# A change to a kernel

A Trainium2 kernel in Tile. Each change is traced through the code before it is run; then its result is given, and at the end why.

## The inputs

From the reference program:

~~~python
D_MODEL = 1024
BATCH = 1
SEQ = 512
DEPTH = 2
CTX_LEN = 256
GRID_W = 64
N_EVEN = (DEPTH + 1) // 2
N_ODD = DEPTH // 2
EPS = 1e-6
M_HEADS = 4
M_HEAD_DIM = D_MODEL // M_HEADS
M_WIDTH = M_HEADS * M_HEAD_DIM
M_CHUNK = 128
M_CONV = 3
P_WINDOWS = (2, 4, 8, 16)
P_GROUPS = len(P_WINDOWS)
P_GROUP_DIM = D_MODEL // P_GROUPS
P_WIDTH = P_GROUPS * P_GROUP_DIM
AB_WIDTH = M_WIDTH + P_WIDTH
N_GATE = 4 * M_HEADS
GATE_OFF = 5 * M_WIDTH + 2 * P_WIDTH
AB_IN = GATE_OFF + N_GATE
A_HEADS = 16
A_KV_HEADS = 4
A_GROUP = A_HEADS // A_KV_HEADS
A_HEAD_DIM = D_MODEL // A_HEADS
A_WIDTH = A_HEADS * A_HEAD_DIM
A_KV_WIDTH = A_KV_HEADS * A_HEAD_DIM
A_WINDOW = 128
A_BLOCK = 128
A_BAND = A_BLOCK + 2 * A_WINDOW
ROPE_BASE = 10000.0
C_IN = 2 * A_WIDTH + 2 * A_KV_WIDTH
kernel_name = 'hybrid_mlstm_pool_swa_diffusion_trunk'
f32 = jnp.float32
_drawn_inputs = setup_inputs
def setup_inputs(seed: int = 0) -> dict:
    key = jax.random.key(seed)
    ks = jax.random.split(key, 20)
    nrm = lambda k, shape, s: jax.random.normal(k, shape, f32) * s
    kg = jax.random.split(ks[9], 2)
    i_bias = nrm(kg[0], (N_EVEN, 2, M_HEADS), 0.1)
    f_bias = jnp.linspace(3.0, 6.0, M_HEADS, dtype=f32) + nrm(kg[1], (N_EVEN, 2, M_HEADS), 0.1)
    return {
        'x': nrm(ks[0], (BATCH, SEQ, D_MODEL), 1.0),
        'c': nrm(ks[1], (BATCH, D_MODEL), 1.0),
        'ctx': nrm(ks[2], (BATCH, CTX_LEN, D_MODEL), 1.0),
        'c_ctx': nrm(ks[3], (D_MODEL,), 1.0),
        'w_mod': nrm(ks[4], (DEPTH, D_MODEL, 3 * D_MODEL), 0.5 * D_MODEL ** -0.5),
        'b_mod': nrm(ks[5], (DEPTH, 3 * D_MODEL), 0.01),
        'g_pre': 1.0 + nrm(ks[6], (DEPTH, D_MODEL), 0.02),
        'g_post': 1.0 + nrm(ks[7], (DEPTH, D_MODEL), 0.02),
        'ab_w_in': nrm(ks[8], (N_EVEN, D_MODEL, AB_IN), D_MODEL ** -0.5),
        'ab_b_gate': jnp.stack([i_bias, f_bias], axis=2).reshape(N_EVEN, N_GATE),
        'ab_conv': nrm(ks[10], (N_EVEN, M_CONV, 2 * M_WIDTH), M_CONV ** -0.5),
        'ab_mnorm': 1.0 + nrm(ks[11], (N_EVEN, M_WIDTH), 0.02),
        'ab_pool_w': nrm(ks[12], (N_EVEN, P_GROUPS, P_GROUP_DIM, P_GROUP_DIM), P_GROUP_DIM ** -0.5),
        'ab_pool_scale': 1.0 + nrm(ks[13], (N_EVEN, P_WIDTH), 0.02),
        'ab_w_out': nrm(ks[14], (N_EVEN, AB_WIDTH, D_MODEL), AB_WIDTH ** -0.5),
        'c_w_in': nrm(ks[15], (N_ODD, D_MODEL, C_IN), D_MODEL ** -0.5),
        'c_sink': nrm(ks[16], (N_ODD, A_HEADS), 1.0),
        'c_w_out': nrm(ks[17], (N_ODD, A_WIDTH, D_MODEL), A_WIDTH ** -0.5),
    }
def setup_inputs(seed=0):
    import zlib
    import numpy as np
    out = dict(_drawn_inputs(seed))
    spreads = {}
    factors = {'g_pre': 3.705, 'g_post': 7.055, 'ab_mnorm': 22.064, 'ab_pool_scale': 8.0, 'c_sink': 64.0}
    for name, (base, spread) in spreads.items():
        noise = np.random.default_rng([zlib.crc32(name.encode()), seed]).standard_normal(out[name].shape)
        drawn = base * np.exp(spread * noise) if base else spread * noise
        out[name] = __import__('jax').numpy.asarray(drawn.astype(out[name].dtype))
    for name, factor in factors.items():
        out[name] = (out[name] * factor).astype(out[name].dtype)
    return out
~~~

## The kernel

This version passes the check below. Parts that the changes do not touch are left out, as marked.

~~~python
from contextlib import ExitStack
import numpy as np
import concourse.bass as bass
import concourse.tile as tile
from concourse import mybir
from concourse.masks import make_identity
from concourse._compat import with_exitstack
F32 = mybir.dt.float32
F32R = mybir.dt.float32r
AF = mybir.ActivationFunctionType
ALU = mybir.AluOpType
AX = mybir.AxisListType
PSUM = bass.MemoryType.PSUM
DRAM = bass.MemoryType.DRAM
P = 128
D = 1024
KT = D // P
NX = 512
NC = 256
T = NX + NC
NT = T // P
H = 4
DH = 256
# ... lines 24 to 80 left out
WSB = 3
GG = (3.0, 1.0, 1.5, 2.0, 2.5)
VK = (8, 8, 8)
HF = 0
C1 = 0
F0 = 2
# ... lines 87 to 103 stand in the diff
KVH = 4
AD = 64
BIG_POS = 60.0
def f32(ap):
    return ap.bitcast(F32)
@with_exitstack
def tile_trunk(ctx: ExitStack, tc: tile.TileContext, x, c, ctx_in, c_ctx, w_mod, b_mod, g_pre, g_post,
# ... lines 111 to 113 left out
    V, S, G, PE, SY = nc.vector, nc.scalar, nc.gpsimd, nc.tensor, nc.sync
# ... lines 115 to 117 left out
    cst = ctx.enter_context(tc.tile_pool(name="cst", bufs=1))
    dram = ctx.enter_context(tc.tile_pool(name="dram", bufs=1, space=DRAM))
# ... lines 120 to 131 left out
    def split(src, hi, lo, hi_eng="a", lo_eng=None):
        if hi_eng == "a":
            S.copy(hi, src)
        elif hi_eng == "g":
            G.tensor_copy(hi, src)
        else:
            V.tensor_copy(hi, src)
        (lo_eng or V).tensor_tensor(lo, src, f32(hi), op=ALU.subtract)
    def ko(ins):
        tc.keep_in_program_order(ins)
    def rstd_from(ssq, n, width, pool, name):
        r = pool.tile([P, width], F32, tag="rs_" + name, name="rs_" + name)
        G.tensor_scalar(r, ssq, 1.0 / n, EPS, op0=ALU.mult, op1=ALU.add)
        r2 = pool.tile([P, width], F32, tag="rr_" + name, name="rr_" + name)
        G.tensor_tensor(r2, r, mhalf[:, 0:width], op=ALU.pow)
        return r2
    cv = cst.tile([P, 144], F32, name="cv")
    cs = cst.tile([P, 2, KT], F32, name="cs")
    A = [cst.tile([P, KT, 2], F32, name=f"A{l}") for l in range(2)]
    Bm = [cst.tile([P, KT, 2], F32, name=f"B{l}") for l in range(2)]
    b1 = [cst.tile([P, KT], F32, name=f"b1_{l}") for l in range(2)]
    mn4 = cst.tile([P, KT], F32, name="mn4")
    ps2 = cst.tile([P, KT], F32, name="ps2")
# ... lines 155 to 165 left out
    WG = 256 + NGATE
    KH = KT // 2
    ggd = [dram.tile([1, D], F32, name=f"ggd{i}") for i in range(3)]
    ysp = [dram.tile([P, T], F32, name=f"ysp{i}") for i in range(8)]
    yp_d = [dram.tile([P, 8, P], F32, name=f"yp{t}") for t in range(NT)]
    part_d = [dram.tile([P, D], F32, name=f"part{t}") for t in range(NT)]
    qk_d = {(n_, h): dram.tile([P, 2, T], F32, name=f"{n_}d{h}") for n_ in "qk" for h in range(H)}
# ... lines 173 to 179 stand in the diff
        return ps0.tile([P, 512], F32, tag=tag, name=nm)
    bias_d = gp.tile([P, NT, 2, H], F32, name="bias_d")
    bias_a = gp.tile([P, NT, 2, H], F32, name="bias_a")
    bias_f = gp.tile([P, NT, 2, H], F32, name="bias_f")
    em = gp.tile([P, NT, 2, H], F32, name="em")
    qv = gp.tile([P, NT, 2, H], F32, name="qv")
    msk = [gp.tile([P, P], F32, name=f"msk{d}") for d in range(2)]
    qdr = dram.tile([NT, 2, H, P], F32, name="qdr")
# ... lines 188 to 195 stand in the diff
    wp = wps.enter_context(tc.tile_pool(name="wp", bufs=6, side="right", reuse_waits="tile"))
    later = []
    def load_p(his, los, i, col0, nm):
        ws = wp.tile([P, 2, 256], F32, tag="ws", name=f"ws_{nm}{i}", bufs=WSB)
        hi = wp.tile([P, 2, WG], F32R, tag="whi", name=f"whi_{nm}{i}")
        lo = wp.tile([P, 2, WG], F32R, tag="wlo", name=f"wlo_{nm}{i}")
# ... lines 202 to 205 left out
    def split_next():
        ws, hi, lo = later.pop(0)
        ko(S.copy(hi, ws))
        ko(V.tensor_tensor(lo, ws, f32(hi), op=ALU.subtract))
# ... lines 210 to 213 left out
    def first_mm(kt, i, tiles=range(NT)):
        hx, ww = ((hhi, 0), (hhi, 1), (hlo, 0))[i]
# ... lines 216 to 220 left out
    with ExitStack() as st0:
        sp = st0.enter_context(tc.tile_pool(name="start", bufs=1, side="right", reuse_waits="tile"))
# ... lines 223 to 301 left out
            ssq = sp.tile([P, 1], F32, tag="ssq", name=f"ssq{t}", bufs=3)
# ... lines 303 to 322 left out
        scale, turned = [], []
# ... lines 324 to 407 left out
    sc_pool = dn.enter_context(tc.tile_pool(name="S", bufs=1, reuse_waits="tile"))
    Sc = [[sc_pool.tile([P, 4, HT], F32R, name=f"S{i}{s_}") for s_ in "hl"] for i in (1, 2, 3)]
    br = dn.enter_context(tc.tile_pool(name="br", bufs=AHEAD, reuse_waits="tile"))
# ... lines 411 to 452 left out
        hi = br.tile([P, 4, 256], F32R, tag="bh", name=f"bh{i}")
        lo = br.tile([P, 4, 256], F32R, tag="bl", name=f"bl{i}")
        S.copy(hi, s_)
        G.tensor_tensor(lo, s_, f32(hi), op=ALU.subtract)
# ... lines 457 to 490 left out
        acc = big(tag, f"v0{gi}").rearrange("p (t c) -> p t c", c=512)
# ... lines 492 to 500 left out
        vs2 = wp.tile([P, 2, DH], F32, tag="ws", name=f"vs0{gi}", bufs=WSB)
# ... lines 502 to 510 left out
            s_make(2)
            produce()
    s_make(3)
# ... lines 514 to 530 stand in the diff
        return evp.tile([P, 2, W_P], F32R, tag="w", name=nm, bufs=3)
    def pool_consts(g):
        SY.dma_start(ivt, inv_cnt[g:g + 1, :].to_broadcast([P, WU]))
# ... lines 534 to 536 left out
    def conv(kind, h, fl):
        ci = (0 if kind == "q" else 8) + 2 * h
        t_ = f32(wide(f"cv_{kind}{h}"))[:, :, 0:WU]
# ... lines 540 to 546 left out
    dd = {}
    def windows(g, up):
# ... lines 549 to 559 left out
        V.tensor_tensor(df, df, ivt.unsqueeze(1).to_broadcast([P, 2, WU]), op=ALU.mult)
# ... lines 561 to 563 left out
        G.tensor_tensor(dl, df, f32(dh), op=ALU.subtract)
        dd[g] = dh, dl
    def silu_flat(g, fl):
# ... lines 567 to 586 stand in the diff
        av = acc[:, 0:768].rearrange("p (t c) -> p t c", c=256)
        if add is not None:
            V.tensor_tensor(t_, av, add[:, 0:768].rearrange("p (t c) -> p t c", c=256), op=ALU.add)
# ... lines 590 to 596 stand in the diff
            g_ = f32(wide(f"rowg_{nm}"))[:, 0, 0:768].rearrange("p (t c) -> p t c", c=256)
            S.activation(g_, av, AF.Tanh, scale=0.5)
            V.scalar_tensor_tensor(t_, g_, 1.0, av, op0=ALU.add, op1=ALU.mult)
# ... lines 600 to 602 left out
    def stream():
        tx, ty = "X", "Y"
        for c_, pair in enumerate(PAIRS):
            (k1, h1), (k2, h2) = pair
            by_row = k1 in "voz"
            X, Y, Z = (None,) * 3
            if k1 == "g":
                pool_consts(h1)
            for p in range(7):
# ... lines 612 to 619 left out
                first, last = p in (0, 1, 3), p in (3, 5, 6)
                ah, al = AOPS[p]
                bh, bl = bops[7 * c_ + p]
# ... lines 623 to 628 stand in the diff
                                             start=(first and j != 1 and k == 0 and i == 0),
                                             stop=(last and k == 3 and i == 2), skip_group_check=True))
                            yield 0.36
# ... lines 632 to 640 left out
                av = acc[:, 0:768].rearrange("p (m c) -> p m c", c=HT) if by_row else col_view(acc)
                if p in (0, 1, 2):
                    kt_ = evp.tile([P, 2, HT], F32, tag=f"p{p}", name=f"p{p}_{c_}")
                    S.copy(kt_, av)
                    if p == 0:
                        p1 = kt_
                    elif p == 1:
# ... lines 648 to 654 stand in the diff
                    fl2 = lambda x_: x_.rearrange("p m c -> p (m c)")
                    if p == 3:
                        row_quad(k1, h1, 0, acc, fl2(p1), f"{c_}a")
# ... lines 658 to 676 left out
                elif p == 6:
                    S.copy(flat[0][:, :, X_A], av[:, :, 0:NX - HT])
                    S.copy(flat[0][:, :, X_B], av[:, :, NX - HT:HT])
                    if k1 == "q":
# ... lines 681 to 687 stand in the diff
    owed = [0.0]
    def run(us):
        owed[0] += us
# ... lines 691 to 699 left out
        G.affine_select(msk[d], msk[d], pattern=[[-1 if d == 0 else 1, P]], compare_op=ALU.is_ge, fill=NEG,
                        base=0, channel_multiplier=1 if d == 0 else -1)
    with ExitStack() as stg:
        gt = stg.enter_context(tc.tile_pool(name="gtmp", bufs=1, side="right", reuse_waits="tile"))
# ... lines 704 to 714 left out
        S.activation(nt_, nt_, AF.Ln, bias=one_c)
# ... lines 716 to 720 left out
        for w, src in enumerate((li, lf)):
# ... lines 722 to 764 left out
        V.tensor_tensor(bias_a, bt, mc, op=ALU.subtract)
        av = bias_a.rearrange("p (c e) d h -> p c e d h", e=2)
# ... lines 767 to 774 left out
        V.tensor_tensor(qv, qv, li, op=ALU.add)
# ... lines 776 to 783 left out
    with ExitStack() as stm:
        mp = stm.enter_context(tc.tile_pool(name="mp", bufs=2, side="right", reuse_waits="tile"))
# ... lines 786 to 833 left out
        side, begun = [], []
# ... lines 835 to 847 left out
    while run(10.0):
        pass
    while mixes:
# ... lines 851 to 894 stand in the diff
                if d == 1 and not odd:
                    segs.append(((t + 1) * P, (t + 2) * P, bias_d))
                if isx:
                    near = (t < 2) if d == 0 else (t >= 2)
                    if near:
                        segs.append((NX, T, bias_a))
                    else:
# ... lines 902 to 912 stand in the diff
            i = 0
            for m in range(2):
                for a_, b_ in ((0, 0), (0, 1), (1, 0)):
                    for a, e_ in (((0, NX), (NX, T)) if isx else ((NX, T),)):
# ... lines 917 to 944 stand in the diff
                turned[h, t] = (at.tile([P, NT, P], F32R, tag="sh", name=f"sh{h}{t}"),
                                at.tile([P, NT, P], F32R, tag="sl", name=f"sl{h}{t}"))
# ... lines 947 to 1083 stand in the diff
        for i in parts:
            ws = wp.tile([P, 2, 256], F32, tag="ws", name=f"ws_{nm}{i}", bufs=WS1)
            pl, sfx = (wp, "") if pool is None else (pool, f"{nm}{i}")
            hi = pl.tile([P, 2, 256], F32R, tag="whi" + sfx, name=f"whi_{nm}{i}")
            lo = pl.tile([P, 2, 256], F32R, tag="wlo" + sfx, name=f"wlo_{nm}{i}")
# ... lines 1089 to 1095 left out
    h1p = r1.enter_context(tc.tile_pool(name="h1p", bufs=1, reuse_waits="tile"))
    h1h = [h1p.tile([P, KT, P], F32R, name=f"h1h{t}") for t in range(4)]
    h1l = [h1p.tile([P, KT, P], F32R, name=f"h1l{t}") for t in range(4)]
    wp = r1.enter_context(tc.tile_pool(name="wp1", bufs=WR1, reuse_waits="tile"))
    r1c = ctx.enter_context(ExitStack())
    wkv = r1c.enter_context(tc.tile_pool(name="wkv", bufs=1, reuse_waits="tile"))
    h1cp = r1c.enter_context(tc.tile_pool(name="h1cp", bufs=1, reuse_waits="tile"))
# ... lines 1103 to 1105 left out
    fc = fcs.enter_context(tc.tile_pool(name="fc", bufs=1, reuse_waits="tile"))
    gg = [fc.tile([P, D], F32, name=f"gg{i}") for i in range(2)]
    fx = fcs.enter_context(tc.tile_pool(name="fx", bufs=2, reuse_waits="tile"))
# ... lines 1109 to 1113 left out
        ssq = fx.tile([P, 1], F32, tag="ssq", name=f"ssqo{t}")
        S.activation(junk, acc, AF.Square, accum_out=ssq)
        r = rstd_from(ssq, D, 1, fx, "f")
        V.scalar_tensor_tensor(junk, acc, r, gg[w_], op0=ALU.mult, op1=ALU.mult)
        V.tensor_tensor(xr, junk, xr, op=ALU.add)
# ... lines 1119 to 1121 left out
        ssq = fx.tile([P, 1], F32, tag="ssq", name=f"sq{t}")
        S.activation(jk, xr, AF.Square, accum_out=ssq)
# ... lines 1124 to 1146 left out
    with ExitStack() as sto:
        op_ = sto.enter_context(tc.tile_pool(name="op", bufs=2, side="right", reuse_waits="tile"))
        po = sto.enter_context(tc.tile_pool(name="po", bufs=3, space=PSUM, reuse_waits="tile"))
        src, fin = {}, {}
        for gi, tiles in enumerate(((0, 1, 2), (3, 4, 5))):
            ny = len(tiles) * P
            accs = [po.tile([P, D], F32, tag="po", name=f"po{t}") for t in tiles]
# ... lines 1154 to 1156 left out
                    ws = op_.tile([P, D], F32, tag="ows", name=f"ows{gi}{k}", bufs=2)
                    SY.dma_start(ws, w_out[0, k * P:(k + 1) * P, :])
                    ys = op_.tile([P, 384], F32, tag="oys", name=f"oys{gi}{k}")
                    SY.dma_start(ys[:, 0:ny], ysp[k][:, c0:c0 + ny])
                    whi = op_.tile([P, D], F32R, tag="owh", name=f"owh{gi}{k}")
                    wlo = op_.tile([P, D], F32R, tag="owl", name=f"owl{gi}{k}")
                    yhi = op_.tile([P, 384], F32R, tag="oyh", name=f"oyh{gi}{k}")
# ... lines 1164 to 1191 left out
    with ExitStack() as sta:
        ap = sta.enter_context(tc.tile_pool(name="ap", bufs=2, side="right", reuse_waits="tile"))
        psM = sta.enter_context(tc.tile_pool(name="psM", bufs=1, space=PSUM, reuse_waits="tile"))
        psf = sta.enter_context(ExitStack())
        psF = psf.enter_context(tc.tile_pool(name="psF", bufs=1, space=PSUM, reuse_waits="tile"))
# ... lines 1197 to 1204 left out
        def open_rope():
            nonlocal apr, cosb, sinb
            stk = sta.enter_context(ExitStack())
            apr = stk.enter_context(tc.tile_pool(name="apr", bufs=2, side="right", reuse_waits="tile"))
# ... lines 1209 to 1245 left out
            tp = psM.tile([P, 512], F32, tag="tp", name=f"trk{t}", bufs=2)
# ... lines 1247 to 1261 left out
                ws = stage.tile([P, 512], F32, tag="ws", name=f"wos{k}{j}", bufs=sb)
# ... lines 1263 to 1288 left out
        psS = sta.enter_context(tc.tile_pool(name="psS", bufs=2, space=PSUM, reuse_waits="tile"))
        psE = sta.enter_context(tc.tile_pool(name="psE", bufs=1, space=PSUM, reuse_waits="tile"))
        r1c.close()
        aprs.close()
        woe = sta.enter_context(tc.tile_pool(name="woe", bufs=1, side="right", reuse_waits="tile"))
        for k in range(NE):
            load_wo(k, woe, wp, NE, WS1)
        apq = sta.enter_context(tc.tile_pool(name="apq", bufs=2, side="right", reuse_waits="tile"))
        ogp = sta.enter_context(tc.tile_pool(name="ogp", bufs=1, side="right", reuse_waits="tile"))
        og = [ogp.tile([P, KT, P], F32, name=f"og{i}") for i in range(4)]
        ap2 = sta.enter_context(tc.tile_pool(name="ap2", bufs=2, side="right", reuse_waits="tile"))
# ... lines 1300 to 1310 left out
            def __init__(self, g, i):
                self.g, self.i, self.nm = g, i, f"{g}{i}"
                self.keys = key_tiles(i)
                self.n = len(self.keys) * P
                self.mx = ap2.tile([P, 4], F32, tag="mx", name="mx" + self.nm)
                self.den = ap2.tile([P, 4], F32, tag="dn", name="dn" + self.nm)
                self.ps, self.hl, self.pv = [], [], None
# ... lines 1318 to 1329 left out
                pS = psS.tile([P, 512], F32, tag="S", name="S" + nm)
# ... lines 1331 to 1342 left out
                    es = ap2.tile([P, 4], F32, tag="es", name="es" + self.nm)
# ... lines 1344 to 1347 left out
            def turn(self, j):
                tp = psM.tile([P, 512], F32, tag="tp", name=f"pt{self.nm}{j}", bufs=2)
                for hh in range(4):
                    ko(PE.transpose(tp[:, hh * P:(hh + 1) * P], self.ps[hh][:, j * P:(j + 1) * P], ident))
                ph_ = ap2.tile([P, 512], F32R, tag="ph", name=f"ph{self.nm}{j}", bufs=LAG + 1)
                pl_ = ap2.tile([P, 512], F32R, tag="pl", name=f"pl{self.nm}{j}", bufs=LAG + 1)
                split(tp, ph_, pl_)
                self.hl.append((ph_, pl_))
            def values(self, j):
                if j == 0:
                    self.pv = psM.tile([P, 512], F32, tag="pv", name="pv" + self.nm)
                for pi, pp_ in enumerate(self.hl[j]):
                    ko(PE.matmul(self.pv, vS[:, self.keys[j], self.g, :], pp_, start=(j == 0 and pi == 0),
                                 stop=(j == len(self.keys) - 1 and pi == 1)))
# ... lines 1362 to 1365 left out
                tg = psM.tile([P, 512], F32, tag="tp", name="tg" + self.nm, bufs=2)
# ... lines 1367 to 1371 left out
            def close(self):
                g, pvv = self.g, self.pv.rearrange("p (j e q) -> p j e q", e=2, q=P)
                ot = ap2.tile([P, 2, P], F32, tag="ot", name="ot" + self.nm)
                S.copy(ot[0:64], pvv[64:128, :, 0, :])
                S.copy(ot[64:128], pvv[0:64, :, 1, :])
                V.tensor_tensor(ot[0:64], pvv[0:64, :, 0, :], ot[0:64], op=ALU.add)
                V.tensor_tensor(ot[64:128], pvv[64:128, :, 1, :], ot[64:128], op=ALU.add)
                (G if g < OGG else V).tensor_tensor(og[self.i][:, 2 * g:2 * g + 2, :], self.gt, ot, op=ALU.mult)
# ... lines 1380 to 1390 left out
                tp = psM.tile([P, 512], F32, tag="tp", name=f"trq{g}{t0}", bufs=2)
# ... lines 1392 to 1411 left out
                        zts[g] = apq.tile([P, 4, 256], F32, tag="zt", name=f"zt{g}")
                hi, lo = loaded[c_]
                acc = psM.tile([P, 512], F32, tag="acc", name=f"acc1{kind}{g}{t0}", bufs=2).rearrange("p (t c) -> p t c", c=256)
# ... lines 1415 to 1454 left out
                acc = psM.tile([P, 512], F32, tag="acc", name=f"fin{i}{b}{n}", bufs=2)[:, 0:w]
# ... lines 1456 to 1484 left out
        def pump():
            while len(prepped) < len(parts):
                p = parts[len(prepped)]
                if p not in ready or len(prepped) - sum(("o",) + q in done for q in parts) >= 2:
                    break
                out_prep(*p)
                prepped.append(p)
# ... lines 1492 to 1522 left out
        waiting = []
        atts = [(int(a[0]), int(a[1])) for a in ORD.split()]
        prev = None
        fill, credit = None, 0.0
        need(("q", 0, 0))
        for _ in range(PRE):
# ... lines 1529 to 1574 left out
        for _ in fill:
# ... lines 1576 to 1623 left out
~~~

## The check

Each version is built for the chip and then run in the instruction-level simulator with its race detector on. The run must end, and the outputs must be finite and agree with the reference within bounds. A version can fail by a data race, a semaphore race, a deadlock, NaN or inf, wrong values, a read of memory that it has not written, or a refusal by the build. The simulator fills memory that was never written with NaN and refuses most reads of bytes that still belong to an earlier tile. Tile gives a tile its slot at its first write; tiles of one tag take their slots in the order in which the code first writes them, while other ready work may be reordered; a deadlock over slots is found when the kernel is built. The race detector takes semaphore waits and drains, with what follows from them, as order. Queue order serves between TensorE's matmuls and transposes, except in the row-tile case below; on another engine it does not order a compute instruction's write after an earlier compute instruction's read, whatever the distance. It also counts as data races, when nothing orders them, two engines on one PSUM bank and 32-partition quadrant, reads included; two matmuls from different row tiles of one tiling mode into one bank and quadrant; and two Pool instructions in which different Q7 cores both read or both write the same 16 partitions, the cores being counted from each operand's start partition. A wait on an engine's compute instruction covers its earlier compute instructions. Most reads of SBUF or PSUM bytes last written under another tensor's name are refused, padding included.

## Change 1, to the kernel above

~~~diff
--- before.py
+++ after.py
@@ -87,17 +87,23 @@
 YS = 1.2
 SIDE = 4
 WINDOWS = (2, 4, 8, 16)
-PAIRS = ((('q', 0), ('k', 0)), (('g', 3), ('u', 3)), (('q', 1), ('k', 1)), (('o', 0), ('z', 0)),
+PAIRS = ((('q', 0), ('k', 0)), (('g', 3), ('u', 3)), (('o', 0), ('z', 0)), (('q', 1), ('k', 1)),
          (('g', 2), ('u', 2)), (('o', 1), ('z', 1)), (('q', 2), ('k', 2)), (('g', 1), ('u', 1)),
-         (('v', 2), ('v', 3)), (('q', 3), ('k', 3)), (('o', 2), ('z', 2)), (('g', 0), ('u', 0)),
-         (('o', 3), ('z', 3)))
+         (('o', 2), ('z', 2)), (('q', 3), ('k', 3)), (('g', 0), ('u', 0)), (('o', 3), ('z', 3)),
+         (('v', 2), ('v', 3)))
 HT = 384
 AHEAD = 5
 EB = 3
-GRUN = (4.0, 3.0, 4.0, 4.0)
+GRUN = (8.0, 4.0, 4.0, 4.0)
 SIDE_US = 2.6
 WB = 3
-FILL = (1.0, 0.8, 0.6, 6.0)
+FILL = (0.5, 1.4, 1.4, 1.4, 9.0, 0.0)
+FSTART = 1
+YTB = 1
+OTB = 5
+EBB = 4
+LAGT = 2
+W0S = 3
 PAD = 8
 GRID_W = 64
 AH = 16
@@ -173,7 +179,8 @@
     row_d = {(n_, h): dram.tile([P, NT, DH], F32, name=f"{n_}d{h}") for n_ in "voz" for h in range(H)}
     l0 = ctx.enter_context(ExitStack())
     gp = l0.enter_context(tc.tile_pool(name="gates", bufs=1, reuse_waits="tile"))
-    ps0 = l0.enter_context(tc.tile_pool(name="ps0", bufs=1, space=PSUM, reuse_waits="tile"))
+    pss = l0.enter_context(ExitStack())
+    ps0 = pss.enter_context(tc.tile_pool(name="ps0", bufs=1, space=PSUM, reuse_waits="tile"))
     def big(tag, nm):
         return ps0.tile([P, 1024], F32, tag=tag, name=nm)
     def bank(tag, nm):
@@ -188,8 +195,10 @@
     dn = ctx.enter_context(ExitStack())
     rr = dn.enter_context(tc.tile_pool(name="rr", bufs=6, reuse_waits="tile"))
     hp_pool = dn.enter_context(tc.tile_pool(name="hT", bufs=1, reuse_waits="tile"))
-    hhi = [hp_pool.tile([P, T], F32R, name=f"hhi{k}") for k in range(KT)]
-    hlo = [hp_pool.tile([P, T], F32R, name=f"hlo{k}") for k in range(KT)]
+    hhi, hlo = [], []
+    for k in range(KT):
+        hhi.append(hp_pool.tile([P, T], F32R, name=f"hhi{k}"))
+        hlo.append(hp_pool.tile([P, T], F32R, name=f"hlo{k}"))
     wps = ctx.enter_context(ExitStack())
     rawp = wps.enter_context(tc.tile_pool(name="rawp", bufs=1, side="right", reuse_waits="tile"))
     raw = [rawp.tile([P, 4, T], F32, name=f"raw{b}") for b in range(2)]
@@ -514,17 +523,18 @@
     produce()
     wps.close()
     ev = ctx.enter_context(ExitStack())
+    eva = ev.enter_context(tc.tile_pool(name="eva", bufs=1, side="right", reuse_waits="tile"))
     evp = ev.enter_context(tc.tile_pool(name="ev", bufs=1, side="right", reuse_waits="tile"))
     W_P = PAD + NX + PAD + NC + PAD
     WU = NX + PAD + NC
     flat = []
     for i in range(2):
-        fl = evp.tile([P, 2, W_P], F32, name=f"flat{i}")
+        fl = eva.tile([P, 2, W_P], F32, name=f"flat{i}")
         G.memset(fl, 0.0)
         flat.append(fl)
-    ivt = evp.tile([P, WU], F32, name="ivt")
-    pwh = evp.tile([P, 2, DH], F32R, name="pwh")
-    pwl = evp.tile([P, 2, DH], F32R, name="pwl")
+    ivt = eva.tile([P, WU], F32, name="ivt")
+    pwh = eva.tile([P, 2, DH], F32R, name="pwh")
+    pwl = eva.tile([P, 2, DH], F32R, name="pwl")
     X_A, X_B = slice(PAD + HT, PAD + NX), slice(2 * PAD + NX, 2 * PAD + T)
     F_A = slice(PAD, PAD + HT)
     def wide(nm):
@@ -567,20 +577,20 @@
         th_ = f32(wide(f"zg{g}"))[:, :, 0:WU]
         S.activation(th_, fl[:, :, PAD:PAD + WU], AF.Tanh, scale=0.5)
         V.scalar_tensor_tensor(fl[:, :, PAD:PAD + WU], th_, 1.0, fl[:, :, PAD:PAD + WU], op0=ALU.add, op1=ALU.mult)
-    def mix(g, zg):
-        yt = f32(wide(f"ytp{g}"))
-        for m in range(2):
-            for (a, e_, o_), tag in (((0, NX, 0), "hp"), ((NX, T, PAD), "tp")):
-                acc = bank(tag, f"mix{g}{m}{a}")
-                for k in range(2):
-                    for i, (ww, dx) in enumerate(((pwh, 0), (pwh, 1), (pwl, 0))):
-                        ko(PE.matmul(acc[:, 0:e_ - a], ww[:, k, m * P:(m + 1) * P], dd[g][dx][:, k, a + o_:e_ + o_],
-                                     start=(k == 0 and i == 0), stop=(k == 1 and i == 2)))
-                ci = 2 * g + m
-                V.scalar_tensor_tensor(yt[:, m, a:e_], acc[:, 0:e_ - a], ps2[:, ci:ci + 1],
-                                       zg[:, m, PAD + a + o_:PAD + e_ + o_], op0=ALU.mult, op1=ALU.mult)
-        for t in range(NT):
-            SY.dma_start(yp_d[t][:, 2 * g:2 * g + 2, :], yt[:, :, t * P:(t + 1) * P])
+    def mix(g, zg, m):
+        for (a, e_, o_), tag in (((0, NX, 0), "hp"), ((NX, T, PAD), "tp")):
+            acc = bank(tag, f"mix{g}{m}{a}")
+            for k in range(2):
+                for i, (ww, dx) in enumerate(((pwh, 0), (pwh, 1), (pwl, 0))):
+                    ko(PE.matmul(acc[:, 0:e_ - a], ww[:, k, m * P:(m + 1) * P], dd[g][dx][:, k, a + o_:e_ + o_],
+                                 start=(k == 0 and i == 0), stop=(k == 1 and i == 2)))
+            ci = 2 * g + m
+            zs = zg[:, m, PAD + a + o_:PAD + e_ + o_]
+            V.scalar_tensor_tensor(zs, acc[:, 0:e_ - a], ps2[:, ci:ci + 1], zs, op0=ALU.mult, op1=ALU.mult)
+        if m:
+            for t in range(NT):
+                o_ = PAD + t * P + (PAD if t >= 4 else 0)
+                SY.dma_start(yp_d[t][:, 2 * g:2 * g + 2, :], zg[:, :, o_:o_ + P])
     mixes = []
     def row_quad(kind, h, half, acc, add, nm):
         t_ = f32(wide(f"row_{nm}"))[:, 0, 0:768].rearrange("p (t c) -> p t c", c=256)
@@ -590,7 +600,7 @@
             av = t_
         if kind == "v":
             if add is None:
-                S.copy(t_, av)
+                V.tensor_copy(t_, av)
         elif kind == "o":
             S.activation(t_, av, AF.Tanh, scale=0.5)
         else:
@@ -623,6 +633,8 @@
                 if by_row:
                     for j in range(3):
                         ts_ = slice(j * P, (j + 1) * P)
+                        if j == 1 and p == 4 and mixes:
+                            mixes.pop(0)()
                         for k in range(4):
                             for i, (xx, ww) in enumerate(((ah, bh), (ah, bl), (al, bh))):
                                 ko(PE.matmul(acc[:, j * 256:j * 256 + 256], xx[k][:, ts_], ww[:, k, :],
@@ -648,7 +660,7 @@
                         p5 = kt_
                     else:
                         u2 = kt_
-                if p == 3 and mixes:
+                if p == 4 and mixes:
                     mixes.pop(0)()
                 produce()
                 if by_row:
@@ -681,7 +693,7 @@
                         conv(k1, h1, flat[0])
                     else:
                         silu_flat(h1, flat[0])
-                        mixes.append(lambda g=h1: mix(g, flat[0]))
+                        mixes.extend([lambda g=h1, m=m: mix(g, flat[0], m) for m in range(2)])
                 yield 0.0
             tx, ty = ty, tx
     dense = stream()
@@ -851,44 +863,80 @@
         mixes.pop(0)()
     ev.close()
     dn.close()
+    pss.close()
     with ExitStack() as sth:
+        hd0 = sth.enter_context(tc.tile_pool(name="heads0", bufs=1, side="right", reuse_waits="tile"))
         hd = sth.enter_context(tc.tile_pool(name="heads", bufs=1, side="right", reuse_waits="tile"))
+        at0 = sth.enter_context(tc.tile_pool(name="attn0", bufs=1, reuse_waits="tile"))
         at = sth.enter_context(tc.tile_pool(name="attn", bufs=2, reuse_waits="tile"))
+        at2 = sth.enter_context(tc.tile_pool(name="attn2", bufs=1, reuse_waits="tile"))
         wo0 = sth.enter_context(tc.tile_pool(name="wo0", bufs=1, reuse_waits="tile"))
         ssqh = gp.tile([P, NT], F32, name="ssqh")
         qk, vt, qbs, ots, hss = {}, {}, {}, {}, {}
-        def load_head(h):
+        tasks = []
+        ps0 = sth.enter_context(tc.tile_pool(name="ps1", bufs=1, space=PSUM, reuse_waits="tile"))
+        class Pinned:
+            def __init__(self, e):
+                self.e = e
+            def __getattr__(self, n_):
+                return lambda *a_, **k_: ko(getattr(self.e, n_)(*a_, **k_))
+        V2, S2 = Pinned(V), Pinned(S)
+        def split2(src, hi, lo, lo_eng=None):
+            S2.copy(hi, src)
+            (lo_eng or V2).tensor_tensor(lo, src, f32(hi), op=ALU.subtract)
+        def load_head(h, at_step):
             s2 = h % 2
-            for n_ in "qk":
-                st_ = at.tile([P, 2, T], F32, tag="st", name=f"st_{n_}{h}")
+            def part(n_):
+                st_ = at0.tile([P, 2, T], F32, tag="st", name=f"st_{n_}{h}", bufs=2)
                 SY.dma_start(st_, qk_d[n_, h])
-                hi = hd.tile([P, 2, T], F32R, tag=f"{n_}h{s2}", name=f"{n_}h{h}")
-                lo = hd.tile([P, 2, T], F32R, tag=f"{n_}l{s2}", name=f"{n_}l{h}")
-                for m in range(2):
-                    split(st_[:, m, :], hi[:, m, :], lo[:, m, :], lo_eng=G)
+                hi = (hd if s2 else hd0).tile([P, 2, T], F32R, tag=f"{n_}h{s2}", name=f"{n_}h{h}")
+                lo = (hd if s2 else hd0 if n_ == "q" else at0).tile([P, 2, T], F32R, tag=f"{n_}l{s2}", name=f"{n_}l{h}")
                 qk[n_, h] = hi, lo
-            qb = at.tile([P, 2, T], F32, tag="qb", name=f"qb{h}", bufs=2)
+                def rnd(m):
+                    split2(st_[:, m, :], hi[:, m, :], lo[:, m, :], lo_eng=G)
+                return rnd
+            def values_part():
+                st_ = at0.tile([P, NT, DH], F32, tag="st", name=f"st_v{h}", bufs=2)
+                SY.dma_start(st_, row_d["v", h])
+                vt[h] = [hd.tile([P, NT, DH], F32R, tag=f"v{s_}{s2}", name=f"v{s_}{h}") for s_ in "hl"]
+                def rnd(t):
+                    split2(st_[:, t:t + 2, :], *(x_[:, t:t + 2, :] for x_ in vt[h]), lo_eng=G)
+                return [lambda t=t: rnd(t) for t in (4, 0, 2)]
+            rq, rk = part("q"), part("k")
+            qb = (hd if s2 else at0).tile([P, 2, T], F32, tag=f"qb{s2}", name=f"qb{h}", bufs=1)
             for d in range(2):
                 SY.dma_start(qb[:, d, :].rearrange("p (t s) -> p t s", s=P),
                              qdr[:, d, h, :].unsqueeze(0).to_broadcast([P, NT, P]))
             qbs[h] = qb
-            st_ = at.tile([P, NT, DH], F32, tag="st", name=f"st_v{h}")
-            SY.dma_start(st_, row_d["v", h])
-            vt[h] = [hd.tile([P, NT, DH], F32R, tag=f"v{s_}{s2}", name=f"v{s_}{h}") for s_ in "hl"]
-            split(st_, *vt[h], lo_eng=G)
+            if at_step < 0:
+                for m in range(2):
+                    rq(m)
+                    rk(m)
+                return values_part()
+            for m in range(2):
+                tasks.append((at_step + 1, lambda m=m: rq(m)))
+                tasks.append((at_step + 1, lambda m=m: rk(m)))
+            tasks.append((at_step + 1, lambda: tasks.extend((now[0] + 1, f_) for f_ in values_part())))
         es, rows, turned = {}, {}, {}
         def decays(h, t):
             isx = t < 4
             qb = qbs[h]
             ts_ = slice(t * P, (t + 1) * P)
             ef = at.tile([P, T], F32, tag="ef", name=f"ef{h}{t}", bufs=EB)
-            eb = at.tile([P, T], F32, tag="eb", name=f"eb{h}{t}", bufs=EB)
+            eb = at.tile([P, T], F32, tag="eb", name=f"eb{h}{t}", bufs=EBB)
             es[h, t] = ef, eb
             col = lambda tl, d: tl[:, t, d, h:h + 1]
             odd = t % 2
             for d, e in ((0, ef), (1, eb)):
-                V.scalar_tensor_tensor(e[:, ts_], qb[:, d, ts_], col(bias_d, d), msk[d], op0=ALU.add, op1=ALU.min)
-                S.activation(e[:, ts_], e[:, ts_], AF.Exp)
+                V2.scalar_tensor_tensor(e[:, ts_], qb[:, d, ts_], col(bias_d, d), msk[d], op0=ALU.add, op1=ALU.min)
+        def decays2(h, t):
+            isx = t < 4
+            qb = qbs[h]
+            ts_ = slice(t * P, (t + 1) * P)
+            ef, eb = es[h, t]
+            col = lambda tl, d: tl[:, t, d, h:h + 1]
+            odd = t % 2
+            for d, e in ((0, ef), (1, eb)):
                 segs = []
                 if d == 0 and odd:
                     segs.append(((t - 1) * P, t * P, bias_d))
@@ -902,11 +950,10 @@
                         segs.append((0, 2 * P, bias_a) if d == 0 else (2 * P, NX, bias_a))
                         segs.append((NX, T, bias_f))
                 for a, e_, bt_ in segs:
-                    S.activation(e[:, a:e_], qb[:, d, a:e_], AF.Exp, bias=col(bt_, d))
+                    S2.activation(e[:, a:e_], qb[:, d, a:e_], AF.Exp, bias=col(bt_, d))
+                S2.activation(e[:, ts_], e[:, ts_], AF.Exp)
         def scores(h, t, tag):
             isx = t < 4
-            s0 = 0 if isx else NX
-            ef, eb = es[h, t]
             pq = big(tag, f"pq{h}{t}")
             den = at.tile([P, 4], F32, tag="den", name=f"den{h}{t}")
             ts_ = slice(t * P, (t + 1) * P)
@@ -917,28 +964,34 @@
                         ko(PE.matmul(pq[:, a:e_], qk["q", h][a_][:, m, ts_], qk["k", h][b_][:, m, a:e_],
                                      start=(i == 0), stop=(i == 5)))
                     i += 1
+            return pq, den
+        def weigh(h, t, pq, den):
+            isx = t < 4
+            s0 = 0 if isx else NX
+            ef, eb = es[h, t]
+            ts_ = slice(t * P, (t + 1) * P)
             if isx:
-                V.scalar_tensor_tensor(ef[:, 0:(t + 1) * P], pq[:, 0:(t + 1) * P], 1.0, ef[:, 0:(t + 1) * P],
-                                       op0=ALU.mult, op1=ALU.mult, accum_out=den[:, 0:1])
-                V.scalar_tensor_tensor(ef[:, NX:T], pq[:, NX:T], 1.0, ef[:, NX:T],
-                                       op0=ALU.mult, op1=ALU.mult, accum_out=den[:, 2:3])
-                V.tensor_tensor(den[:, 0:1], den[:, 0:1], den[:, 2:3], op=ALU.add)
+                V2.scalar_tensor_tensor(ef[:, 0:(t + 1) * P], pq[:, 0:(t + 1) * P], 1.0, ef[:, 0:(t + 1) * P],
+                                        op0=ALU.mult, op1=ALU.mult, accum_out=den[:, 0:1])
+                V2.scalar_tensor_tensor(ef[:, NX:T], pq[:, NX:T], 1.0, ef[:, NX:T],
+                                        op0=ALU.mult, op1=ALU.mult, accum_out=den[:, 2:3])
+                V2.tensor_tensor(den[:, 0:1], den[:, 0:1], den[:, 2:3], op=ALU.add)
             else:
-                V.scalar_tensor_tensor(ef[:, NX:(t + 1) * P], pq[:, NX:(t + 1) * P], 1.0, ef[:, NX:(t + 1) * P],
-                                       op0=ALU.mult, op1=ALU.mult, accum_out=den[:, 0:1])
-            V.scalar_tensor_tensor(eb[:, t * P:T], pq[:, t * P:T], 1.0, eb[:, t * P:T],
-                                   op0=ALU.mult, op1=ALU.mult, accum_out=den[:, 1:2])
+                V2.scalar_tensor_tensor(ef[:, NX:(t + 1) * P], pq[:, NX:(t + 1) * P], 1.0, ef[:, NX:(t + 1) * P],
+                                        op0=ALU.mult, op1=ALU.mult, accum_out=den[:, 0:1])
+            V2.scalar_tensor_tensor(eb[:, t * P:T], pq[:, t * P:T], 1.0, eb[:, t * P:T],
+                                    op0=ALU.mult, op1=ALU.mult, accum_out=den[:, 1:2])
             rd = at.tile([P, 2], F32, tag="rd", name=f"rd{h}{t}")
-            V.scalar_tensor_tensor(rd, den[:, 0:2], -1.0, den[:, 0:2], op0=ALU.mult, op1=ALU.max)
-            V.tensor_tensor(rd, rd, em[:, t, :, h], op=ALU.max)
-            V.reciprocal(rd, rd)
-            S.activation(eb[:, t * P:T], eb[:, t * P:T], AF.Copy, scale=rd[:, 1:2])
+            V2.scalar_tensor_tensor(rd, den[:, 0:2], -1.0, den[:, 0:2], op0=ALU.mult, op1=ALU.max)
+            V2.tensor_tensor(rd, rd, em[:, t, :, h], op=ALU.max)
+            V2.reciprocal(rd, rd)
+            V2.tensor_scalar(eb[:, t * P:T], eb[:, t * P:T], rd[:, 1:2], None, op0=ALU.mult)
             if t * P > s0:
-                V.tensor_scalar(eb[:, s0:t * P], ef[:, s0:t * P], rd[:, 0:1], None, op0=ALU.mult)
-            V.scalar_tensor_tensor(eb[:, ts_], ef[:, ts_], rd[:, 0:1], eb[:, ts_], op0=ALU.mult, op1=ALU.add)
+                V2.tensor_scalar(eb[:, s0:t * P], ef[:, s0:t * P], rd[:, 0:1], None, op0=ALU.mult)
+            V2.scalar_tensor_tensor(eb[:, ts_], ef[:, ts_], rd[:, 0:1], eb[:, ts_], op0=ALU.mult, op1=ALU.add)
             if isx:
-                V.scalar_tensor_tensor(eb[:, NX:T], ef[:, NX:T], rd[:, 0:1], eb[:, NX:T],
-                                       op0=ALU.mult, op1=ALU.add)
+                V2.scalar_tensor_tensor(eb[:, NX:T], ef[:, NX:T], rd[:, 0:1], eb[:, NX:T],
+                                        op0=ALU.mult, op1=ALU.add)
             rows[h, t] = eb
         def turn(h, t, part):
             if (h, t) not in turned:
@@ -947,137 +1000,192 @@
             sh, sl = turned[h, t]
             g = ((0, 1, 2), (3, 4, 5))[part] if t < 4 else (4, 5)
             n = len(g)
-            tp = bank("tp", f"stp{h}{t}{g[0]}")
+            tp = bank(("tp", "hp")[part], f"stp{h}{t}{g[0]}")
             for j, s in enumerate(g):
                 ko(PE.transpose(tp[:, j * P:(j + 1) * P], rows[h, t][:, s * P:(s + 1) * P], ident))
             tv = tp[:, 0:n * P].rearrange("p (s q) -> p s q", q=P)
-            split(tv, sh[:, g[0]:g[0] + n, :], sl[:, g[0]:g[0] + n, :])
+            split2(tv, sh[:, g[0]:g[0] + n, :], sl[:, g[0]:g[0] + n, :])
         def values(h, t):
             sh, sl = turned[h, t]
             vh, vl = vt[h]
             if h not in hss:
                 hss[h] = at.tile([P, NT, DH], F32, tag="hs", name=f"hs{h}")
+            hs, to = hss[h], ots[h, t]
             stl = (0, 1, 2, 3, 4, 5) if t < 4 else (4, 5)
-            ph = bank("hp", f"ph{h}{t}")
+            ph = bank("ph", f"ph{h}{t}")
             for j, s in enumerate(stl):
                 for i, (ss, vv) in enumerate(((sh, vh), (sh, vl), (sl, vh))):
                     ko(PE.matmul(ph[:, 0:DH], ss[:, s, :], vv[:, s, :], start=(j == 0 and i == 0),
                                  stop=(j == len(stl) - 1 and i == 2)))
-            S.copy(hss[h][:, t, :], ph[:, 0:DH])
-        def load_oz(h):
-            for n_ in "oz":
-                ots[n_, h] = at.tile([P, NT, DH], F32, tag=f"{n_}t", name=f"{n_}t{h}", bufs=1)
-                SY.dma_start(ots[n_, h], row_d[n_, h])
+            V2.scalar_tensor_tensor(hs[:, t, :], to, 1.0, ph[:, 0:DH], op0=ALU.add, op1=ALU.mult)
+            return lambda: S2.activation(to, hs[:, t, :], AF.Square, accum_out=ssqh[:, t:t + 1])
+        def load_o(h, t):
+            ots[h, t] = at2.tile([P, DH], F32, tag="ot", name=f"ot{h}{t}", bufs=OTB)
+            SY.dma_start(ots[h, t], row_d["o", h][:, t, :])
+        def load_z(h):
+            ots["z", h] = at2.tile([P, NT, DH], F32, tag="zt", name=f"zt{h}", bufs=1)
+            SY.dma_start(ots["z", h], row_d["z", h])
         def norm_head(h):
-            to, zz, hs = ots["o", h], ots["z", h], hss[h]
-            ssq = ssqh
-            V.scalar_tensor_tensor(hs, to, 1.0, hs, op0=ALU.add, op1=ALU.mult)
-            for t in range(NT):
-                S.activation(to[:, t, :], hs[:, t, :], AF.Square, accum_out=ssq[:, t:t + 1])
-            r2 = rstd_from(ssq, 4 * DH, NT, gp, "hd")
-            G.tensor_tensor(hs, hs, zz, op=ALU.mult)
-            for t in range(NT):
-                V.tensor_scalar(hs[:, t, :], hs[:, t, :], r2[:, t:t + 1], None, op0=ALU.mult)
+            zz, hs = ots["z", h], hss[h]
+            r2 = rstd_from(ssqh, 4 * DH, NT, gp, "hd")
+            def rest(t):
+                V2.scalar_tensor_tensor(hs[:, t, :], hs[:, t, :], r2[:, t:t + 1], zz[:, t, :],
+                                        op0=ALU.mult, op1=ALU.mult)
+            return [lambda t=t: rest(t) for t in range(NT)]
         yts = {}
         def turn_y(h, m, g0, g1):
             hs, ci = hss[h], 2 * h + m
             if (h, m) not in yts:
-                yts[h, m] = at.tile([P, T], F32, tag="yt", name=f"yt{h}{m}")
+                yts[h, m] = at2.tile([P, T], F32, tag="yt", name=f"yt{h}{m}", bufs=YTB)
             yt = yts[h, m]
-            tp = bank("tp", f"ytp{h}{m}{g0}")
+            tp = bank("hp" if g0 else "tp", f"ytp{h}{m}{g0}")
             for t in range(g0, g1):
                 ko(PE.transpose(tp[:, (t - g0) * P:(t - g0 + 1) * P], hs[:, t, m * P:(m + 1) * P], ident))
-            S.activation(yt[:, g0 * P:g1 * P], tp[:, 0:(g1 - g0) * P], AF.Copy, scale=mn4[:, ci:ci + 1])
+            S2.activation(yt[:, g0 * P:g1 * P], tp[:, 0:(g1 - g0) * P], AF.Copy, scale=mn4[:, ci:ci + 1])
             if g1 == NT:
                 SY.dma_start(ysp[ci], yt)
         wres, ytl = {}, {}
+        now = [-1]
         def load_w0(n, k):
-            ws = wo0.tile([P, 512], F32, tag="ws", name=f"w0s{n}{k}", bufs=2)
+            ws = wo0.tile([P, 512], F32, tag="ws", name=f"w0s{n}{k}", bufs=W0S)
             SY.dma_start(ws, w_out[0, (8 + k) * P:(9 + k) * P, n * 512:n * 512 + 512])
-            hi = wo0.tile([P, 512], F32R, tag="wh", name=f"w0h{n}{k}", bufs=8)
-            lo = wo0.tile([P, 512], F32R, tag="wl", name=f"w0l{n}{k}", bufs=8)
-            split(ws, hi, lo, lo_eng=G)
-            wres[n, k] = hi, lo
+            def rnd():
+                hi = wo0.tile([P, 512], F32R, tag="wh", name=f"w0h{n}{k}", bufs=8)
+                lo = wo0.tile([P, 512], F32R, tag="wl", name=f"w0l{n}{k}", bufs=8)
+                split2(ws, hi, lo, lo_eng=G if n else V2)
+                wres[n, k] = hi, lo
+            return rnd
         def load_y(n, t):
-            ys = wo0.tile([P, 8, P], F32, tag="ys", name=f"y0s{n}{t}")
+            ys = wo0.tile([P, 8, P], F32, tag="ys", name=f"y0s{n}{t}", bufs=1)
             SY.dma_start(ys, yp_d[t])
-            hi = wo0.tile([P, 8, P], F32R, tag="yh", name=f"y0h{n}{t}", bufs=2)
-            lo = wo0.tile([P, 8, P], F32R, tag="yl", name=f"y0l{n}{t}", bufs=2)
-            split(ys, hi, lo, lo_eng=G)
-            ytl[n, t] = hi, lo
+            def rnd(b):
+                if b == 0:
+                    ytl[n, t] = [wo0.tile([P, 8, P], F32R, tag="y" + s_, name=f"y0{s_}{n}{t}", bufs=2) for s_ in "hl"]
+                sl = slice(4 * b, 4 * b + 4)
+                split2(ys[:, sl, :], *(x_[:, sl, :] for x_ in ytl[n, t]), lo_eng=G if n or t else V2)
+                ytl[n, t, b] = True
+            return [lambda b=b: rnd(b) for b in range(2)]
+        seq = [(n, t) for n in range(2) for t in range(NT)]
         def fill_units():
-            seq = [(n, t) for n in range(2) for t in range(NT)]
-            load_y(0, 0)
-            for k in range(8):
-                load_w0(0, k)
-            acc = None
             for u, (n, t) in enumerate(seq):
-                if t % 2 == 0:
-                    acc = big("Y", f"f{n}{t}")
+                dst = bank("fa", f"f{n}{t}")
                 if u + 1 < len(seq):
-                    load_y(*seq[u + 1])
-                hi, lo = ytl[n, t]
-                dst = acc[:, (t % 2) * 512:(t % 2) * 512 + 512]
+                    tasks[0:0] = [(now[0] + 1, f_) for f_ in load_y(*seq[u + 1])]
                 for k in range(8):
+                    while (n, t, k // 4) not in ytl or (n, k) not in wres:
+                        yield None
+                    hi, lo = ytl[n, t]
                     wh, wl = wres[n, k]
                     for i, (yy, ww) in enumerate(((hi, wh), (hi, wl), (lo, wh))):
                         ko(PE.matmul(dst, yy[:, k, :], ww, start=(k == 0 and i == 0), stop=(k == 7 and i == 2)))
                     if n == 0 and t == NT - 1:
-                        load_w0(1, k)
+                        tasks.append((now[0] + 1, load_w0(1, k)))
                     yield 0.69
-                if t % 2:
-                    po_ = wo0.tile([P, 2, 512], F32, tag="po_", name=f"po_{n}{t}")
-                    S.copy(po_, acc.rearrange("p (t c) -> p t c", c=512))
-                    for j in range(2):
-                        SY.dma_start(part_d[t - 1 + j][:, n * 512:n * 512 + 512], po_[:, j, :])
+                po_ = wo0.tile([P, 512], F32, tag="po", name=f"po_{n}{t}", bufs=2)
+                S2.copy(po_, dst)
+                SY.dma_start(part_d[t][:, n * 512:n * 512 + 512], po_)
+                yield None
         filler = fill_units()
         owed[0] = 0.0
         def fill(us):
             owed[0] += us
             while owed[0] > 0:
-                d = next(filler, None)
-                if d is None:
+                d = next(filler, 0)
+                if not d:
                     owed[0] = 0.0
-                    return False
+                    return d is None
                 owed[0] -= d
             return True
         items = [(h, t) for h in range(H) for t in (4, 5, 0, 1, 2, 3)]
         NI = len(items)
-        load_head(0)
-        decays(*items[0])
-        decays(*items[1])
-        ends = []
-        for n in range(NI + 2):
+        v0_rnd = load_head(0, -1)
+        for i_ in range(2):
+            decays(*items[i_])
+            decays2(*items[i_])
+        for f_ in load_y(0, 0):
+            f_()
+        w0_rnd = [load_w0(0, k) for k in range(W0S)]
+        def w0_next(m):
+            for k in range(m, m + 4):
+                w0_rnd[k]()
+                if k + W0S < 8:
+                    w0_rnd.append(load_w0(0, k + W0S))
+        w0_next(0)
+        ends, square = [], None
+        def pump(n):
+            while n > 0:
+                i_ = next((i for i, e in enumerate(tasks) if e[0] <= now[0]), None)
+                if i_ is None:
+                    break
+                tasks.pop(i_)[1]()
+                n -= 1
+        for n in range(NI + LAGT + 1):
+            now[0] = n
+            ctx_step = n < NI and items[n][1] >= 4
+            fb, fa = FILL[2:4] if ctx_step else FILL[0:2]
+            mine = [e[1] for e in ends if e[0] <= n]
+            ends = [e for e in ends if e[0] > n]
+            tn, vn = n - LAGT, n - LAGT - 1
+            if 0 <= tn < NI:
+                turn(*items[tn], 0)
+            if square:
+                square()
+                square = None
+            pump(1)
             if n < NI:
                 h, t = items[n]
-                if n % 6 == 1 and h + 1 < H:
-                    load_head(h + 1)
-                if n % 6 == 2:
-                    load_oz(h)
-                scores(h, t, "XZ"[n % 2])
-            fill(FILL[0])
-            if 1 <= n <= NI:
-                turn(*items[n - 1], 0)
+                if n % 6 == 2 and h + 1 < H:
+                    load_head(h + 1, n)
+                load_o(h, t)
+                if n % 6 == 5:
+                    load_z(h)
+                got = scores(h, t, "XZ"[n % 2])
+            else:
+                fill(fa)
+            if 0 <= tn < NI and items[tn][1] < 4:
+                turn(*items[tn], 1)
             if n + 2 < NI:
                 decays(*items[n + 2])
-            if ends:
-                turn_y(*ends.pop(0))
-            if 2 <= n:
-                values(*items[n - 2])
-                if (n - 2) % 6 == 5:
-                    h_ = (n - 2) // 6
-                    norm_head(h_)
-                    ends += [(h_, m, g0, g1) for m in range(2) for g0, g1 in ((0, 4), (4, 6))]
-            fill(FILL[1])
-            if 1 <= n <= NI and items[n - 1][1] < 4:
-                turn(*items[n - 1], 1)
-            fill(FILL[2])
-        fill(FILL[3])
-        while ends:
-            turn_y(*ends.pop(0))
+            if n < NI:
+                weigh(h, t, *got)
+            if n == 0:
+                w0_next(4)
+                for f_ in v0_rnd:
+                    f_()
+            pump(1)
+            if n + 2 < NI:
+                decays2(*items[n + 2])
+            if not 0 <= vn:
+                fill(fa)
+            else:
+                fill(fb)
+                square = values(*items[vn])
+                if mine:
+                    turn_y(*mine.pop(0))
+                fill(fa)
+                if vn % 6 == 5:
+                    square()
+                    square = None
+                    h_ = vn // 6
+                    rest = norm_head(h_)
+                    if n >= NI:
+                        fill(2.0)
+                        for f_ in rest:
+                            f_()
+                    else:
+                        tasks[0:0] = [(n + 1, f_) for f_ in rest]
+                    ends += [(n + 3 + i_, (h_, m, g0, g1))
+                             for i_, (m, g0, g1) in enumerate(((0, 0, 4), (0, 4, 6), (1, 0, 4), (1, 4, 6)))]
+            pump(3)
+        fill(FILL[4])
+        for e in ends:
+            turn_y(*e[1])
             fill(0.7)
-        while fill(10.0):
-            pass
+        now[0] += 5
+        while tasks or fill(10.0):
+            for _, f_ in tasks:
+                f_()
+            tasks = []
     l0.close()
     def load_q(src, col0, nm, pool=None, lo_eng=None, his=None, los=None, parts=range(4)):
         his, los = [] if his is None else his, [] if los is None else los
~~~

### Trace

1. Inventory, in the diff's order.
 - Constants: `PAIRS` reordered, `FILL` six entries, new `EBB`, `LAGT`, `W0S`, `YTB`, `OTB`.
 - `ps0` goes into its own stack `pss`. `hhi`/`hlo` are created interleaved.
 - New right-side pool `eva` holds `flat`, `ivt`, `pwh`, `pwl`.
 - `mix` is split per `m` and writes in place into `flat[0]`; banks "hp" and "tp".
 - The "v" row copy moves to VectorE. `mixes` is popped at p == 4.
 - Heads: `pss.close()`, new PSUM pool `ps1`, pinned engines `V2`/`S2`, `tasks`, `decays2`, `weigh`, per-tile "ot", "zt" in `at2`.
 - Output filler: bank "fa", "ys" with bufs=1, rounding deferred into `tasks`, `pump(n)`, a new main loop and tail.

2. `mix`. For a=NX, o_=8, `zs` covers 528:784 of W_P = 792; the t=4 DMA starts at 8+512+8 = 528. The columns agree. In the new `PAIRS` each ("g","u") pair is followed by an ("o","z") pair, so both halves leave at its p == 4 (j == 1, then after its matmuls) before a "q" pair rewrites `flat[0]`. `dd[g]` keeps two of the three "w" slots and `row_quad` for "o" takes one, the same occupancy as the old `yt`. The matmuls land in other banks than the open `acc`. No fault is seen.

3. PSUM in `ps1`. X and Z are 2 banks each; tp, hp, ph, fa are one each: 8 banks. `big` and `bank` read `ps0` from the enclosing scope, and it is rebound after `pss.close()`. No "Y" is asked for in the new head code. Fits.

4. First weights. `w0_rnd` starts with 3; `w0_next(0)` runs k = 0..3 and appends 3..6, `w0_next(4)` runs 4..7 and appends 7. Each fourth "ws" is allocated after a rounding. Closed.

5. Head loads. `load_head(h+1, n)` at n = 6h+2 appends five tasks for 6h+3; `norm_head` of the previous head puts six `rest` tasks in front. Five pumps a step give: five rests at 6h+3, the sixth and q, k, q, k about 6h+4, well before `scores` at 6h+6. V of head 3 is rounded at n = 18 and 19, before `values` at 21. `turn_y` starts at n0+3, after all rests. `hs` (bufs=2) for head h+2 is first written at 6h+15; the last `turn_y` of h is at 6h+14. Closed.

6. `load_y`: "ys" has `bufs=1`, and its DMA is issued at once, while rounding is `tasks[0:0] = [(now[0] + 1, f_) for f_ in load_y(*seq[u + 1])]`, inserted at the front. Question: can rounding of u+1 be placed ahead of rounding of u? That needs unit u to start while the roundings of u are still queued. The filler must be run.

7. Filler run, 0.69 per k, `owed` zeroed at each `yield None`.
 - n=0: 1.4 gives 3; n=1: 0.73 gives 2; n=2: 0.75 gives 2; n=3: -0.13, then 1.27 gives k=8 and the None. Unit 0 ends.
 - n=4: 3; n=5: 6; n=6 (context, 1.4): 8, then None. Unit 1 ends.
 - n=7: 5; n=8: 7; n=9: 8, None. Unit 2 ends.
 - The pattern repeats: unit 3 on 10–12, 4 on 13–15, 5 on 16–18, 6 on 19–21, 7 from 22.
 Roundings queued at the start of unit u-1 are always pumped one step later here, so the middle is in order. `load_w0(1,k)` roundings queued at 16–18 are done by 19, as unit 6 reaches them.

8. Tail. n=24: the extra `fill(fa)` brings unit 7 to 8, `fill(fb)` meets its None, `fill(fa)` starts unit 8 (loads y 9, time 25) with 3. n=25: 5, then 7; y 9 is rounded by the pumps. n=26: first fill gives 8 and None; `fill(fb)` starts unit 9, which issues `load_y` for 10 with time 27. Fills continue to 3, and `fill(2.0)` to 6. `pump(3)` with `now[0]` = 26 cannot take time 27. The loop ends with both roundings of 10 still queued.

9. After the loop: `fill(FILL[4])` = 9.0 does the last two k of unit 9 and stops at its None. Nothing pumps. After the first `turn_y`, `fill(0.7)` starts unit 10: it calls `load_y` for 11 before its own wait for `(n, t, k // 4)`. That issues the DMA into ys 11 and puts its roundings in front. `tasks` is now [11 b0, 11 b1, 10 b0, 10 b1]. The generator yields None; the remaining `fill(0.7)` calls do the same.

10. `now[0] += 5`, then `for _, f_ in tasks: f_()` runs that list in order. Rounding 11 b0 issues `S2.copy(hi, src)` from ys 11; rounding 10 issues its own afterwards. `S2` is `Pinned(S)`, whose calls pass through `ko`, that is `tc.keep_in_program_order`. Dependencies:
 - ScalarE copy of 11 needs the DMA into ys 11;
 - that DMA needs the sole "ys" slot, held by ys 10;
 - ys 10 is released only after its last readers, the ScalarE copies of 10 and their subtractions;
 - those copies are held behind the copy of 11.
 This is a cycle.

11. Does anything break it? Another slot: no, `bufs=1`. An earlier rounding of 10: `pump` is called only in the loop. Reordering: the copies are pinned. ys 10 is first written before ys 11, so the slot cannot pass the other way. The Trainium skill does not say how the pin is built; its name and use make it program order on that engine.

12. Remaining places: `V2.scalar_tensor_tensor(hs…)` has one PSUM input and writes SBUF, legal; `po_` evacuates "fa" before the next unit writes it. The SBUF total cannot be formed from the printed lines.

13. Weighing: the only fault found is certain on every schedule, since the list order is fixed when the code is traced. The forecast is a deadlock over the "ys" slot, found at build, before any value can be compared. The uncertainty is in the hand count of fills and in the strictness of the pin.

Verdict before the run: it deadlocks (chance of passing: 13 in 100).

### Result

The version deadlocked.

~~~text
DeadlockException: Deadlock detected!
Tile y0s15_7489 (needed by I-7490, InstDMACopy from kernel.py::1060) is waiting for a slot of tag 'ys' of pool 'wo0' (bufs=1); all of that tag's slots are held by y0s14_7416.
Tile owh02_7692 (needed by I-7698, InstTensorCopy from kernel.py::140) is waiting for a slot of tag 'owh' of pool 'op' (bufs=2); all of that tag's slots are held by owh00_7632, owh01_7662.
Tile oyh02_7694 (needed by I-7696, InstTensorCopy from kernel.py::140) is waiting for a slot of tag 'oyh' of pool 'op' (bufs=2); all of that tag's slots are held by oyh00_7634, oyh01_7664.
Tile ows04_7748 (needed by I-7749, InstDMACopy from kernel.py::1266) is waiting for a slot of tag 'ows' of pool 'op' (bufs=2); all of that tag's slots are held by ows02_7688, ows03_7718.
Tile oys04_7750 (needed by I-7751, InstDMACopy from kernel.py::1268) is waiting for a slot of tag 'oys' of pool 'op' (bufs=2); all of that tag's slots are held by oys02_7690, oys03_7720.
Tile ws_k3_8084 (needed by I-8087, InstDMACopy from kernel.py::1197) is waiting for a slot of tag 'ws' of pool 'wp1' (bufs=3); all of that tag's slots are held by ws_k0_8066, ws_k1_8072, ws_k2_8078.
If the tiles on a line above must be live at the same time, raise bufs= for their tag or give some of them another tag.
  line 1728, in kernel: with tile.TileContext(nc) as tc:
~~~

## Trying a fix

Steps 9 and 10 found this: "y0s15" waits for the sole "ys" slot (bufs=1), held by "y0s14". The "owh", "oyh", "ows", "oys" and "ws_k3" lines likely follow from it. The repair lets both roundings of a unit be issued before the next `load_y`.

~~~diff
--- before.py
+++ after.py
@@ -1070,4 +1070,6 @@
             for u, (n, t) in enumerate(seq):
                 dst = bank("fa", f"f{n}{t}")
+                while (n, t, 1) not in ytl:
+                    yield None
                 if u + 1 < len(seq):
                     tasks[0:0] = [(now[0] + 1, f_) for f_ in load_y(*seq[u + 1])]
~~~

With the wait first, unit 10 yields until its own two roundings have run; only then is ys 11 loaded and queued, so the pinned copies follow slot order. The final loop drains `tasks` between fills, so it still ends, and unit 0 is rounded beforehand. No tile or byte is added. The remaining risk is a fault that the deadlock hid, such as a race or wrong values elsewhere in this large change. Chance of passing: 82 in 100.

The patched version passed the check.

The pass bears out the cycle over "ys" and shows that the deadlock hid no other fault that the check finds; the patched version was not run on a chip. The patch removes the cycle itself: the roundings of one unit are now always issued before the load of the next y tile. It gives up letting a unit's first four k start before its second rounding is issued, in the tail too. The insertion at the head of `tasks` is another place where the order could be mended. That the other waits followed from "ys" agrees with the pass.

## Why change 1 failed

A pinned order must not place a tile's reader ahead of the readers of the earlier tile whose slot it waits for. The rule comes from the code and the message. Before the change `load_y` called `split(ys, hi, lo, lo_eng=G)` straight after its DMA, so each y tile's readers were issued before the next y tile was loaded, and `split` did not pin them.

On a chip. The build stops while the instructions are being ordered, so no program exists and nothing reaches a chip.

The trace in hindsight. The forecast was right, and by the real cause. Steps 8 to 10 decided it. The fill count recomputes: unit 8 starts at n = 24 with 3 values of k, reaches 7 at n = 25, and ends at n = 26; unit 9 then reaches 1, 3 and 6, and `fill(9.0)` completes it. Step 10 rested on an assumption about `keep_in_program_order`, taken from its name and use; the deadlock supports it. The hand count of fills, left open in step 13, is borne out by the pair of tiles in the message. The SBUF total was left open in step 12; the patched version keeps the same pools and tiles and passed, so the space did suffice.

To carry over. Where deferred, engine-pinned work reads tiles of a one-slot tag, run the queue through the loop's end and the drain after it. Check that inserting at the front never puts a later tile's reader before the earlier tile's. With n slots the same holds for a tile and the one n tiles later in its tag, if the tiles between them hold the other slots as long.
